# A change to a kernel

A Trainium2 kernel in raw Bass. Each change is traced through the code before it is run; then its result is given, and at the end why.

## The inputs

From the reference program:

~~~python
D_MODEL = 1024
BATCH = 1
SEQ = 128
DEPTH = 2
DEC_BATCH = 1
DEC_SEQ = 1024
PAST_LEN = 256
GRID_W = 64
N_EVEN = (DEPTH + 1) // 2
N_ODD = DEPTH // 2
MOD_CHUNKS = 6
EPS = 1e-6
CONV_DIM = D_MODEL // 2
CONV_W = 3
N_Q_HEADS = 8
N_KV_HEADS = 2
GQA_GROUP = N_Q_HEADS // N_KV_HEADS
HEAD_DIM = (D_MODEL // 2) // N_Q_HEADS
WINDOW = 128
ATTN_BLOCK = 128
ROPE_BASE = 10000.0
AB_IN = 3 * CONV_DIM + (N_Q_HEADS + 2 * N_KV_HEADS) * HEAD_DIM
AB_OUT = CONV_DIM + N_Q_HEADS * HEAD_DIM
GLA_HEADS = 4
GLA_DK = (D_MODEL // 2) // GLA_HEADS
GLA_DV = D_MODEL // GLA_HEADS
GLA_RANK = 16
GLA_GATE_NORM = 16.0
GLA_CHUNK = 64
GLA_IN = 2 * GLA_HEADS * GLA_DK + 2 * GLA_HEADS * GLA_DV + 2 * GLA_RANK
D_FF = 4 * D_MODEL
NEG_INF = -1e30
kernel_name = 'hybrid_diffusion_conv_swa_gla_step'
_drawn_inputs = setup_inputs
def setup_inputs(seed: int = 0) -> dict:
    key = jax.random.key(seed)
    ks = jax.random.split(key, 24)
    f32 = jnp.float32
    def nrm(k, shape, s):
        return jax.random.normal(k, shape, f32) * s
    return {
        'x_prompt': nrm(ks[0], (BATCH, SEQ, D_MODEL), 1.0),
        'x_sample': nrm(ks[1], (DEC_BATCH, DEC_SEQ, D_MODEL), 1.0),
        'cache_k': nrm(ks[2], (DEC_BATCH, N_EVEN, PAST_LEN, N_KV_HEADS, HEAD_DIM), 1.0),
        'cache_v': nrm(ks[3], (DEC_BATCH, N_EVEN, PAST_LEN, N_KV_HEADS, HEAD_DIM), 1.0),
        'state_fwd': nrm(ks[4], (DEC_BATCH, N_ODD, GLA_HEADS, GLA_DK, GLA_DV), 0.5),
        'state_bwd': nrm(ks[5], (DEC_BATCH, N_ODD, GLA_HEADS, GLA_DK, GLA_DV), 0.5),
        'c': nrm(ks[6], (DEC_BATCH, D_MODEL), 1.0),
        'c_ctx': nrm(ks[7], (D_MODEL,), 1.0),
        'mod_w': nrm(ks[8], (DEPTH, D_MODEL, MOD_CHUNKS * D_MODEL), D_MODEL ** -0.5),
        'mod_b': nrm(ks[9], (DEPTH, MOD_CHUNKS * D_MODEL), 0.02),
        'norm_g': 1.0 + nrm(ks[10], (DEPTH, 4, D_MODEL), 0.05),
        'ab_w_in': nrm(ks[11], (N_EVEN, D_MODEL, AB_IN), D_MODEL ** -0.5),
        'conv_w': nrm(ks[12], (N_EVEN, CONV_W, CONV_DIM), CONV_W ** -0.5),
        'attn_sink': nrm(ks[13], (N_EVEN, N_Q_HEADS), 1.0),
        'ab_w_out': nrm(ks[14], (N_EVEN, AB_OUT, D_MODEL), AB_OUT ** -0.5),
        'gla_w_in': nrm(ks[15], (N_ODD, D_MODEL, GLA_IN), D_MODEL ** -0.5),
        'gla_gate_w': nrm(ks[16], (N_ODD, 2, GLA_RANK, GLA_HEADS * GLA_DK), GLA_RANK ** -0.5),
        'gla_gate_b': nrm(ks[17], (N_ODD, 2, GLA_HEADS * GLA_DK), 0.1),
        'gla_norm_g': 1.0 + nrm(ks[18], (N_ODD, GLA_DV), 0.05),
        'gla_w_out': nrm(ks[19], (N_ODD, GLA_HEADS * GLA_DV, D_MODEL), (GLA_HEADS * GLA_DV) ** -0.5),
        'mlp_w1': nrm(ks[20], (DEPTH, D_MODEL, D_FF), D_MODEL ** -0.5),
        'mlp_w2': nrm(ks[21], (DEPTH, D_FF, D_MODEL), D_FF ** -0.5),
    }
def setup_inputs(seed=0):
    import zlib
    import numpy as np
    out = dict(_drawn_inputs(seed))
    spreads = {}
    factors = {'cache_k': 3.552,
     'cache_v': 3.131,
     'state_fwd': 25.86,
     'state_bwd': 29.274,
     'attn_sink': 8.0,
     'gla_norm_g': 8.595}
    for name, (base, spread) in spreads.items():
        noise = np.random.default_rng([zlib.crc32(name.encode()), seed]).standard_normal(out[name].shape)
        drawn = base * np.exp(spread * noise) if base else spread * noise
        out[name] = __import__('jax').numpy.asarray(drawn.astype(out[name].dtype))
    for name, factor in factors.items():
        out[name] = (out[name] * factor).astype(out[name].dtype)
    return out
~~~

## The kernel

This version passes the check below. Parts that the changes do not touch are left out, as marked.

~~~python
from contextlib import ExitStack, contextmanager
import numpy as np
import concourse.bass as bass
from concourse import mybir
ALU = mybir.AluOpType
ACT = mybir.ActivationFunctionType
F32 = mybir.dt.float32
F32R = mybir.dt.float32r
U8 = mybir.dt.uint8
AX_X = mybir.AxisListType.X
P = 128
D = 1024
DC = D // P
TILES = 9
# ... lines 15 to 28 left out
GH = 4
DV = 256
# ... lines 31 to 35 left out
SLOTS = 4
# ... lines 37 to 41 left out
class Tally:
# ... lines 43 to 46 left out
    def last(self, sem, lag=0):
# ... lines 48 to 51 left out
    def next(self, sem, n=1):
        self.n[sem.name] = self.n.get(sem.name, 0) + n
        return self.last(sem)
    add = next
# ... lines 56 to 58 left out
        before = dict(self.n)
# ... lines 60 to 67 left out
def build(nc, io):
    base = 16512
    Q = TILES * D * 4
    RA, RB, RC, RD = (base + i * Q for i in range(4))
    RW = base + 4 * Q
    PANEL = D * 4
    RS = RW + 3 * SLOTS * PANEL
    RK = RS + 9248
    def at(name, shape, dt, offset):
        return nc.alloc_sbuf_tensor_at(name, shape, dt, offset=offset)
    x_in = at("x_in", [P, TILES, D], F32, RB)
    mod_w = [at(f"mod_w{i}", [P, 2 * D], F32, (RA, RC)[i // 4] + 8192 * (i % 4)) for i in range(DC)]
    mod_p = [at(f"mod_p{i}", [P, D], F32, RW + (6 + i) * PANEL) for i in range(MODS)]
    mod_a = at("mod_a", [P, 512], F32, RW + 11 * PANEL)
    mod_r = at("mod_r", [P, 256], F32, RW + 11 * PANEL + 2048)
    csil = at("csil", [P, DC, MOD_ROWS], F32, RW + 11 * PANEL + 3072)
# ... lines 84 to 95 left out
    c_cv = at("c_cv", [P, TOK], F32, RS)
    u_cv = at("u_cv", [P, 1156], F32, RS + 4608)
# ... lines 98 to 112 left out
    gq = at("gq", [P, TILES, GH, P], F32, RD)
    gk = at("gk", [P, TILES, GH, P], F32, RD + Q // 2)
    gv = at("gv", [P, TILES, D], F32, RB)
    bc_f = at("bc_f", [P, TILES, GH, P], F32, RA)
    bc_b = at("bc_b", [P, TILES, GH, P], F32, RC)
    og_s = [at(f"og_s{i}", [P, D], F32, o) for i, o in enumerate((RS + 4608, RW + 11 * PANEL))]
    r_t = at("r_t", [3 * ZR, TOK], F32R, RS)
    relu = [at(f"relu{i}", [P, GN], F32, RS + 1536 * i) for i in range(2)]
    sqr = [at(f"sqr{i}", [P, GN], F32, RS + 3072 + 1536 * i) for i in range(2)]
    h32 = [at(f"h32_{i}", [P, GN], F32, RS + 6144 + 1536 * i) for i in range(2)]
# ... lines 123 to 135 left out
    gate1 = [at("gate10", [P, 2, D], F32, RA + TAIL), at("gate11", [P, 2, D], F32, RC)]
    gate2 = [at("gate20", [P, 2, D], F32, RC + TAIL), at("gate21", [P, 2, D], F32, RA + TAIL)]
    hid = [[pair_of(f"hid{l}{i}", [P, GN], o + TAIL + 3072 * i, o + TAIL + 3072 * i + 1536) for i in range(2)]
           for l, o in ((0, RD), (1, RB))]
    order4 = (0, 2, 1, 3)
    p_raw = [at(f"p_raw{s}", [P, DC, P], F32, RW + 2 * PANEL * order4[s]) for s in range(SLOTS)]
    p_lo = [at(f"p_lo{s}", [P, DC, P], F32R, RW + 2 * PANEL * order4[s]) for s in range(SLOTS)]
    p_hi = [at(f"p_hi{s}", [P, DC, P], F32R, RW + 2 * PANEL * order4[s] + PANEL) for s in range(SLOTS)]
    xn = at("xn", [P, GT, D], F32, RW + 8 * PANEL)
    t_g = at("t_g", [P, D], F32, RW + 11 * PANEL)
    w = RW
    st = [at(f"st{i}", [P, GH, DV], F32, w + 4096 * i) for i in range(2)]
    gap = [at(f"gap{i}", [P, 4, GH * P // 2], F32, o) for i, o in enumerate((w + 8192, w + 12288, w + 36864)[:3])]
    xx = [[at(f"xx{i}{x}", [P, GH, P], F32, w + 16384 + 4096 * i + 2048 * x) for x in range(2)] for i in range(2)]
    og = [at(f"og{i}", [P, D], F32, o) for i, o in enumerate((w + 45056, RS))]
    qh = at("qh", [P, GH, P], F32, w + 24576)
    kh = at("kh", [P, GH, P], F32, w + 26624)
    khn = [at(f"khn{i}", [P, GH, P], F32, w + 28672 + 2048 * i) for i in range(2)]
    att = [at(f"att{i}", [P, GH, P], F32, w + 32768 + 2048 * i) for i in range(2)]
    oo = [at(f"oo{i}", [P, D], F32, o) for i, o in enumerate((w + 36864, w + 32768))]
    tile_at = [w + 40960] + [RA + 18432 + 4096 * i for i in range(4)] + [RC + 18432 + 4096 * i for i in range(4)]
    o_b = [at(f"o_b{i}", [P, D], F32, tile_at[i]) for i in range(TILES)]
    m_hi = [at(f"m_hi{i}", [P, DC, P], F32R, tile_at[i]) for i in range(TILES)]
    m_lo = [at(f"m_lo{i}", [P, DC, P], F32R, RB + 4096 * i) for i in range(TILES)]
    g_x = [at(f"g_x{i}", [P, TOK], F32, o) for i, o in enumerate((w + 32768, RA + 18432))]
    g_l = at("g_l", [P, TOK], F32, w + 37376)
    gw = [at(f"gw{i}", [3 * ZR, GH * P], F32, o) for i, o in enumerate((w + 41984, RK + 3104))]
# ... lines 163 to 168 stand in the diff
    rs4 = at("rs4", [P, TILES, 2, GH], F32, RK + 6304)
    k = RK
    ident = at("ident", [P, P], F32, k)
    ones = at("ones", [P, P], F32, k + 512)
    vec1 = at("vec1", [P, P], F32, k + 1024)
    vec2 = at("vec2", [P, P], F32, k + 1536)
    mods = at("mods", [P, 2, KINDS, DC, 2], F32, k + 2048)
    sink = at("sink", [P, 8], F32, k + 2880)
    eps = at("eps", [P, 1], F32, k + 2912)
    one1 = at("one1", [P, 1], F32, k + 2944)
    junk_n = at("junk_n", [P, D], mybir.dt.bfloat16, k + 3104)
    st_n = at("st_n", [P, 2, 4, 4, TILES], F32, k + 5152)
    assert k + 6592 <= nc.sbuf_usable_end
    rows1 = at("rows1", [P, P], F32, RS)
    rows2 = at("rows2", [P, P], F32, RS + 512)
    rows3 = at("rows3", [2 * DC, P], F32, RS + 1024)
    x_d = io["x_scratch"]
    og_d = io["og_scratch"]
    with ExitStack() as ctx:
        ps = ctx.enter_context(nc.psum_tensor("ps", [P, 8, 512], F32))
        psf = ps[:, :, :].rearrange("p b n -> p (b n)")
        def sem(name):
            return ctx.enter_context(nc.semaphore(name))
        const_in = sem("const_in")
        mod_landed = [sem(f"mod_landed{i}") for i in range(DC)]
        modp_landed = [sem(f"modp_landed{i}") for i in range(MODS)]
        modp_used = sem("modp_used")
# ... lines 196 to 269 left out
        gw_lo = sem("gw_lo")
        g_ln = sem("g_ln")
        g_neg = sem("g_neg")
        g_sum = sem("g_sum")
        d_ready = sem("d_ready")
        e_ready = sem("e_ready")
        xt_ready = sem("xt_ready")
        gram_ready = sem("gram_ready")
        gram_taken = sem("gram_taken")
        diag_ready = sem("diag_ready")
        khn_t = sem("khn_t")
        khn_ready = sem("khn_ready")
        ob_ready = sem("ob_ready")
        ob_taken = sem("ob_taken")
        upd_ready = sem("upd_ready")
        st_ready = sem("st_ready")
        st_in = sem("st_in")
        stf_in = sem("stf_in")
        st_out = sem("st_out")
        o_ready = sem("o_ready")
        o_sum = sem("o_sum")
        o_sq = sem("o_sq")
        o_rcp = sem("o_rcp")
        o_gate = sem("o_gate")
        o_nrm = sem("o_nrm")
        ot_ready = sem("ot_ready")
        gm_hi = sem("gm_hi")
# ... lines 297 to 302 stand in the diff
        ek_ready = sem("ek_ready")
        k0_ready = sem("k0_ready")
        block = ctx.enter_context(nc.Block())
        N_CONST = 6
        O_BANK, TURN_BANK, ROWS_BANK, ROPE_BANK, KC_BANK = 3, 3, 2, 7, 5
        ROUNDS = 2 * KINDS - 2
        LATE = ROUNDS * DC
        IN_PANELS = 2 + 4 + 3 * CC
        UNITS = IN_PANELS * GROUPS
        CONV_UNIT = 6 * GROUPS
        PAIRS = 4 * TILES
        FIRST_USED = DC
        TURN_RING = (5, 6, 7, 3)
        RING = len(TURN_RING)
        TURN_MODS, COND_BANK = 4, 4
        PIECES = 2 * GROUPS
        MIXED = [(g, part) for g in range(GROUPS) for part in (1, 0)]
        MIX_CHUNKS = tuple(range(CC, DC)) + tuple(range(CC))
        OUT_SLOTS = ((0, 1, 2), (3, 0, 1), (2, 0, 1))
        OUT_ORDER = ((0, 1, 2), (1, 2, 0), (1, 2, 0))
        OUT_USES = [sum(s.count(i) for s in OUT_SLOTS) for i in range(GT + 1)]
        TURNS = [0] + list(range(TILES - 1, 0, -1))
        NL = len(LEVELS)
        WIDE = 1
        FINE = NL - WIDE
        def updates_done(n):
            return n if n < TILES else TILES - 1 + 2 * (n - TILES + 1)
# ... lines 330 to 336 left out
        def s_bank(u):
            return psf[:, (4 + 2 * u) * 512:(6 + 2 * u) * 512]
# ... lines 339 to 364 left out
        def acc(t):
            return psf[:, 0:2 * 512] if t == GT else psf[:, (2 + 2 * t) * 512:(4 + 2 * t) * 512]
# ... lines 367 to 380 left out
        def z_step(q, step):
            i, s = divmod(q - step - Z_FIRST, 4)
            return i if s == 0 and 0 <= i < 2 * GH else None
# ... lines 384 to 394 left out
        def _(sp):
# ... lines 396 to 506 left out
                def down(f):
                    feed([(0, P, 0, DC, w2[f])])
                for g in range(GROUPS):
                    n = UNROLLED[layer][g]
                    for f in range(n):
                        up(f)
                        if g or f:
                            down((f - 1) % NF)
                    with T.loop(sp, (NF - n) // 2, [(pan_used, 4)]) as i:
                        for f in range(2):
                            up(i * 2 + (n + f))
                            down(i * 2 + (n + f - 1))
                down(NF - 1)
            out_panels(0, 4)
            mlp_panels(0)
            gla = io["gla_w_in"][0]
            feed([(0, P, ZR * j, ZR * (j + 1), gla[:, GLA_IN - ZR:].rearrange("(k p) n -> p k n", p=P)) for j in range(3)])
            for f in range(8):
                feed([(0, P, 0, DC, columns(gla[:, 0:3 * D], f))])
            for q in range(2 * OP_PANELS):
                c, part = q % DC, 1 if value_panels(q) else 2
                feed([(0, P, 0, DC, gla[P * c:P * (c + 1), part * D:(part + 1) * D].rearrange("p (c n) -> p c n", n=P))])
            sp.wait_ge(g_sum, 2 * GH)
            sp.dma_start(masks[:], io["c_masks"]).then_inc(mask_in, 16)
            sp.wait_ge(acc_done[GT - 1], ACC_AFTER_GLA_IN)
            sp.dma_start(st[1][:], io["state_bwd"][0, 0].rearrange("h k v -> k h v")).then_inc(st_in, 16)
            sp.wait_ge(st_out, 16)
# ... lines 534 to 539 stand in the diff
            sp.wait_ge(gla_free, 1)
            feed(out_rows(1, 0))
            feed(out_rows(1, 1))
            sp.wait_ge(upd_ready, updates_done(2 * (TILES - 1)))
            feed(out_rows(1, 2))
            sp.wait_ge(o_ready, 2 * (TILES - 1))
            sp.wait_ge(st_out, 32)
            out_panels(1, 3)
            mlp_panels(1)
            half = D // 2
            for t, c, done, value in ((6, slice(0, D), pool_sum, 1), (7, slice(0, D), x_new, 34), (8, slice(half, D), x_new, 35),
                                      (8, slice(0, half), pool_sum, 2)):
                sp.wait_ge(done, value)
                sp.dma_start(io["y_sample"][0, P * (t - 1):P * t, c], xt[1][:, t, c]).then_inc(y_last, 16)
            sp.wait_ge(y_last, 64)
        def closing(tile):
            return [("q0", tile, 0)] if tile else []
        def key_order():
            return [tile for tile in TURNS if tile < TILES - 1]
        def factor_order():
            out = []
            for a, tile in enumerate(TURNS):
                for level in range(NL):
                    if LEVELS[level] > 1:
                        out.append(("S", tile, level))
                    out.append(("M", tile, level))
                    if level == 1 and a:
                        out += closing(TURNS[a - 1])
# ... lines 568 to 571 left out
            return out + closing(TURNS[-1])
        factor_at = {x: i for i, x in enumerate(factor_order())}
        FACTORS = len(factor_at)
        def gap_order():
            out = []
            for a, tile in enumerate(TURNS):
                for level in range(NL):
                    out.append(("g", tile, level))
                    if level == 3 and a and TURNS[a - 1] in key_order():
                        out.append(("k0", TURNS[a - 1], 0))
                if tile:
                    out.append(("q1", tile, 0))
            out.append(("k0", TURNS[-1], 0))
# ... lines 585 to 597 left out
        def factor(m):
            return ps[:, E_BANK[m % 2], :].rearrange("p (h n) -> p h n", h=GH)
        def by_parity(m, s):
            return m[:, :, :].rearrange("p (m s) n -> p m s n", s=2)[:, :, s, :]
        def turned_o(s):
            return psf[:, 0:2 * 512].rearrange("p (m s n) -> p m s n", s=2, n=P)[:, :, s, :]
        def pool_gla(pool):
            pool.wait_ge(g_sum, 2 * GH)
            pool.wait_ge(pan_used, SLOTS + FEEDS_TO_GLA - 2)
            gaps = gap_order()
            def scale_keys(tile):
                n = key_order().index(tile)
                pool.wait_ge(ek_ready, n + 1)
                pool.wait_ge(gram_ready, 8 * (TURNS.index(tile) + 1))
                nc.gpsimd.tensor_tensor(gk[:, tile], gk[:, tile], ek[:], ALU.mult).then_inc(k0_ready, 1)
            for r, (kind, tile, level) in enumerate(gaps):
                if kind == "g" and level == 6 and TURNS.index(tile) and TURNS[TURNS.index(tile) - 1] in key_order():
                    scale_keys(TURNS[TURNS.index(tile) - 1])
# ... lines 616 to 618 left out
                if kind in ("k0", "q1"):
                    b = bc_b if kind == "q1" else bc_f
                    ref = tot_b[:, tile].unsqueeze(2) if kind == "q1" else b[:, tile, :, P - 1:P]
                    nc.gpsimd.tensor_tensor(plain(out), b[:, tile], ref.broadcast_to([P, GH, P]), ALU.subtract).then_inc(d_ready, 1)
# ... lines 623 to 634 left out
            scale_keys(TURNS[-1])
        @block.gpsimd
        def _(pool):
# ... lines 638 to 644 left out
            for tile in range(TILES):
# ... lines 646 to 650 left out
                nc.gpsimd.tensor_tensor(oo[tile % 2][:], o_b[tile][:], og[tile % 2][:], ALU.mult).then_inc(o_gate, 1)
                pool.wait_ge(o_gate, tile + 1)
                pool.wait_ge(o_rcp, tile + 1)
                x = oo[tile % 2][:].rearrange("p (h v) -> p h v", h=GH)
                nc.gpsimd.tensor_tensor(x, x, rs4[:, tile, 1, :].unsqueeze(2).broadcast_to([P, GH, DV]), ALU.mult).then_inc(o_nrm, 1)
# ... lines 656 to 667 left out
            nc.gpsimd.tensor_tensor(x, x, xn[:, 0, :], ALU.add).then_inc(pool_sum, 1)
            pool.wait_ge(y_scaled, 3)
            x = xt[1][:, TILES - 1, 0:D // 2]
            nc.gpsimd.tensor_tensor(x, x, xn[:, GT - 1, 0:D // 2], ALU.add).then_inc(pool_sum, 1)
        @block.scalar
        def _(act):
# ... lines 674 to 690 left out
            def turn_take(bank, g, layer, kind, c, hi=None):
# ... lines 692 to 696 left out
                for out in ([h32[n % 2][:]] if hi is None else [h32[n % 2][:], hi]):
                    for lo, up, cond in conds(g):
                        last = nc.scalar.activation(out[:, lo * P:up * P], ps[:, bank, lo * P:up * P], ACT.Identity,
                                                    bias=mods[:, layer, kind, c, cond:cond + 1],
                                                    scale=mods[:, layer, kind + 1, c, cond:cond + 1])
                last.then_inc(tr_read, 1)
            def panel_split_hi(s, pieces=1, width=P):
                act.wait_ge(pan_in[s], T.next(pan_in[s], 16 * pieces))
                nc.scalar.activation(p_hi[s][:, :, 0:width], p_raw[s][:, :, 0:width], ACT.Copy).then_inc(pan_hi, 1)
            def first_square(g):
                for t in range(GT):
# ... lines 708 to 710 left out
                    own(nc.scalar.activation(junk_n[:], x_in[:, i, :], ACT.Square, scale=1.0 / 32,
# ... lines 712 to 714 left out
            def late_rows(q):
# ... lines 716 to 718 left out
                nc.scalar.activation(mod_r[:], ps[:, ROWS_BANK, 0:256], ACT.Copy).then_inc(mod_rows, 1)
            def unit_take(u):
# ... lines 721 to 725 left out
                if p < 6:
                    dst = k_t[:, cols] if p == 0 else v_t[:, cols] if p == 1 else q_t[:, p - 2, cols]
                    nc.scalar.activation(dst, src, ACT.Copy, scale=1.0 if p < 2 else HD ** -0.5).then_inc(unit_read[b], 1)
                    return
                i, part = divmod(p - 6, 3)
                if part == 1:
# ... lines 732 to 735 left out
                    if n == 0:
                        nc.scalar.activation(u_cv[:, 1:P + 1], ps[:, b, 0:P], ACT.Copy)
                        nc.scalar.activation(u_cv[:, P + 3:GN + 3], ps[:, b, P:GN], ACT.Copy).then_inc(unit_read[b], 1)
                    else:
                        nc.scalar.activation(u_cv[:, GN * n + 3:GN * (n + 1) + 3], src, ACT.Copy).then_inc(unit_read[b], 1)
# ... lines 741 to 745 left out
                nc.scalar.activation(c_cv[:, cols], src, ACT.Copy).then_inc(unit_read[b], 1)
# ... lines 747 to 750 left out
            nc.scalar.activation(mod_a[:], ps[:, ROWS_BANK, :], ACT.Copy).then_inc(mod_rows, 1)
# ... lines 752 to 774 left out
            def turned_weights(p):
                n = pair_width(p)
                for u in range(2):
                    act.wait_ge(pt_ready, 2 * p + u + 1)
                    last = nc.scalar.activation(wide(weights(p)[1][u])[:, 0:n], s_bank(u)[:, 0:n], ACT.Copy)
                last.then_inc(pt_a, 1)
            def output_take(p):
                b, j = divmod(p, 4)
                act.wait_ge(pv_ready, p + 1)
                nc.scalar.activation(q_t[:, j, b * P:(b + 1) * P], ps[:, O_BANK, 2 * P:3 * P], ACT.Copy).then_inc(ao_taken, 1)
            def mixed_hi(i):
                g, part = MIXED[i]
                cols = slice(GN * g, GN * (g + 1))
                if part == 0:
                    act.wait_ge(conv_m, GROUPS * (CC - 1) + g + 1)
                    act.wait_ge(cache_out, 32)
                    nc.scalar.activation(conv_hi[:, :, cols], conv_f[:, :, cols], ACT.Copy).then_inc(mix_hi, 1)
                else:
                    if g:
                        act.wait_ge(ao_taken, PAIRS)
                    nc.scalar.activation(at_hi[g][:], q_t[:, :, cols], ACT.Copy).then_inc(mix_hi, 1)
# ... lines 796 to 800 left out
            for u in range(UNITS):
# ... lines 802 to 819 left out
                if 6 <= u < 9:
                    act.wait_ge(v_turned, u - 5)
                    nc.scalar.activation(v_n[:, GT * (u - 6):GT * (u - 5), :],
                                         ps[:, ROPE_BANK, 0:GN].rearrange("p (t n) -> p t n", t=GT), ACT.Copy).then_inc(v_read, 1)
                if u == 16:
                    act.wait_ge(kc_turned, 1)
                    nc.scalar.activation(kc_t[:], ps[:, KC_BANK, 0:2 * P], ACT.Copy)
                    nc.scalar.activation(k_out[:], ps[:, KC_BANK, 2 * P:3 * P], ACT.Copy).then_inc(kc_read, 1)
# ... lines 828 to 831 left out
            def post_square(layer, part, g, t):
# ... lines 833 to 835 left out
                own(nc.scalar.activation(junk_n[:], acc(slot), ACT.Square, scale=1.0 / 32, accum_out=st_n[:, layer, 2 * part, 0, i:i + 1]))
                nc.scalar.activation(st_n[:, layer, 2 * part, 1, i:i + 1], st_n[:, layer, 2 * part, 0, i:i + 1], ACT.Sqrt,
                                     bias=eps[:, 0:1]).then_inc(post_root, 1)
            def pre_square(layer, part, g):
                for t in range(GT):
# ... lines 841 to 845 left out
                    own(nc.scalar.activation(junk_n[:], xt[layer][:, i, :], ACT.Square, scale=1.0 / 32,
# ... lines 847 to 849 left out
            def gate_take(dst, bank, q):
                act.wait_ge(gate_done, T.next(gate_done))
                nc.scalar.activation(dst[:, q // 2, 512 * (q % 2):512 * (q % 2 + 1)], ps[:, bank, :], ACT.Copy).then_inc(gate_read, 1)
# ... lines 853 to 878 left out
            def up_take(layer, i):
# ... lines 880 to 883 left out
                T.add(up_read[b])
# ... lines 885 to 932 left out
            T.add(up_read[0])
            T.add(up_read[1])
# ... lines 935 to 937 left out
            def part_take(out, func=ACT.Copy, **kw):
# ... lines 939 to 945 left out
                T.add(part_read[b])
                return b
            def qk_take(p, n):
                if p == 0:
# ... lines 950 to 952 left out
                    nc.scalar.activation(r_t[:, GN * n:GN * (n + 1)], ps[0:3 * ZR, b, 0:GN], ACT.Copy).then_inc(r_hi, 1)
                    T.add(part_read[b])
                else:
                    dst, scale = (gq, P ** -0.5) if p < 5 else (gk, 1.0)
                    part_take(dst[:, 3 * n:3 * n + 3, (p - 1) % 4, :], scale=scale)
# ... lines 958 to 982 left out
            def v_take(g):
                for t in range(GT):
                    act.wait_ge(acc_done[t], T.next(acc_done[t]))
                    nc.scalar.activation(gv[:, 3 * g + t, :], acc(t), ACT.Copy).then_inc(acc_read[t], 1)
                    T.add(acc_read[t])
# ... lines 988 to 1005 left out
            def z_exp(i):
                act.wait_ge(g_neg, i + 1)
                nc.scalar.activation(g_l[:], g_l[:], ACT.Exp).then_inc(act_own, 1)
                T.add(act_own)
# ... lines 1010 to 1012 left out
            for t in range(GT):
                T.add(acc_read[t], OUT_USES[t] + GROUPS)
# ... lines 1015 to 1018 left out
            for q in range(2 * OP_PANELS):
# ... lines 1020 to 1023 left out
                if q == Z_FIRST - 4:
                    act.wait_ge(gla_in, 96)
                    for d in range(2):
                        nc.scalar.activation(gw_h[d][2 * ZR:3 * ZR, :], gw[d][2 * ZR:3 * ZR, :], ACT.Copy)
                        nc.scalar.activation(gw_r[d][0:2 * ZR, :], gw[d][0:2 * ZR, :], ACT.Copy).then_inc(gw_hi, 1)
# ... lines 1029 to 1039 left out
            def decays():
                act.wait_ge(g_sum, 2 * GH)
                nc.scalar.activation(dec[:, 0:TILES, :], bc_f[:, :, :, P - 1], ACT.Exp, scale=1 / GATE_NORM)
                nc.scalar.activation(dec[:, TILES:2 * TILES, :], tot_b[:], ACT.Exp, scale=1 / GATE_NORM).then_inc(dec_ready, 1)
            def exp_factor(kind, tile, level=0):
# ... lines 1045 to 1051 left out
                if kind in ("k1", "q0"):
                    nc.scalar.activation(out, (bc_b if kind == "k1" else bc_f)[:, tile], ACT.Exp, scale=s).then_inc(e_ready, 1)
                elif kind == "q1":
                    r = gap_at[(kind, tile, 0)]
                    act.wait_ge(d_ready, r + 1)
                    nc.scalar.activation(out, plain(gap_of(r)), ACT.Exp, scale=-s).then_inc(e_ready, 1)
                else:
# ... lines 1059 to 1062 left out
                    y = out.rearrange("p h (b s n) -> p s (h b) n", s=2, n=n)
                    nc.scalar.activation(y, x.rearrange("p s (b n) -> p s b n", n=n), ACT.Exp,
                                         scale=-s if kind == "S" else s).then_inc(e_ready, 1)
            def exp_keys(tile):
                n, r = key_order().index(tile), gap_at[("k0", tile, 0)]
                if n == 0:
                    for i in range(2):
                        act.wait_ge(og_out[i], 16 * ((TILES + 1 - i) // 2))
                else:
                    act.wait_ge(k0_ready, n)
                act.wait_ge(d_ready, r + 1)
                nc.scalar.activation(ek[:], plain(gap_of(r)), ACT.Exp, scale=-1 / GATE_NORM).then_inc(ek_ready, 1)
            def place_wide(a, level):
                n = LEVELS[level]
                bank = (8 * a + 1 + level) % 2
                act.wait_ge(gram_ready, 8 * a + 2 + level)
                act.wait_ge(diag_ready, a + 1)
                x = ps[:, bank, :].rearrange("p (h n) -> p h n", h=GH)
                for b in range(P // n):
                    rows, c = slice(n * b, n * (b + 1)), n * (b + 1 - 2 * (b % 2))
                    last = nc.scalar.activation(att[a % 2][rows, :, c:c + n], x[rows, :, c:c + n], ACT.Copy)
                last.then_inc(wide_placed, 1)
            turns = [0]
            def turn_take_k(bank):
                n = turns[0]
                turns[0] += 1
                act.wait_ge(khn_t, n + 1)
# ... lines 1090 to 1095 stand in the diff
            for a, tile in enumerate(TURNS):
                for level in range(NL):
                    if LEVELS[level] > 1:
                        exp_factor("S", tile, level)
                    exp_factor("M", tile, level)
                    if level == 0:
                        if a >= 2:
                            act.wait_ge(ob_ready, a - 1)
                        act.wait_ge(gram_ready, 8 * a + 1)
                        nc.scalar.activation(att[a % 2][:].rearrange("p h n -> p (h n)"), ps[:, 0, :], ACT.Copy,
                                             scale=2.0).then_inc(diag_ready, 1)
                    if level == 0 and a:
                        turn_take_k(3)
                    if level == 1 and a:
                        for x in closing(TURNS[a - 1]):
                            exp_factor(*x)
                    if level == 2:
                        place_wide(a, 0)
                        if tile != 1:
                            exp_factor("k1", tile)
                    if level == 3 and a and TURNS[a - 1] in key_order():
                        exp_keys(TURNS[a - 1])
                    if level == 3 and a == 0:
                        decays()
# ... lines 1120 to 1125 stand in the diff
                    exp_factor("q1", tile)
            exp_keys(TURNS[-1])
            for x in closing(TURNS[-1]):
                exp_factor(*x)
            act.wait_ge(xt_ready, FACTORS)
            act.sem_inc(gla_free, 1)
            turn_take_k(2)
            turn_take_k(7)
            o_take(TILES - 1)
            def load_og(tile):
                if tile >= 2:
                    act.wait_ge(o_gate, tile - 1)
                act.dma_start(og[tile % 2][:], og_d[tile]).then_inc(og_in[tile % 2], 16)
            def head_norm(tile):
                if tile:
                    act.wait_ge(o_sum, tile)
                for h in range(GH):
                    last = nc.scalar.activation(junk_n[:, h * DV:(h + 1) * DV], o_b[tile][:, h * DV:(h + 1) * DV], ACT.Square,
                                                accum_out=rs4[:, tile, 0, h:h + 1])
                own(last)
                nc.scalar.activation(rs4[:, tile, 1, :], rs4[:, tile, 0, :], ACT.Sqrt, bias=eps[:, 0:1],
                                     scale=1.0 / DV).then_inc(o_sq, 1)
            def gated_hi(tile):
                act.wait_ge(ot_ready, tile + 1)
                for s in range(2):
                    last = nc.scalar.activation(by_parity(m_hi[tile], s), turned_o(s), ACT.Copy, scale=vec2[:, 72 + s:73 + s])
                last.then_inc(gm_hi, 1)
            for tile in range(TILES):
# ... lines 1154 to 1160 left out
                if tile == 1:
                    act.wait_ge(st_ready, TILES - 1 + 2)
                    act.dma_start(io["new_state_fwd"][0, 0].rearrange("h k v -> k h v"), st[1][:]).then_inc(st_out, 16)
# ... lines 1164 to 1172 left out
        def _(dve):
# ... lines 1174 to 1182 left out
            T.add(sq_ready, 2)
# ... lines 1184 to 1187 left out
            def first_scale(g):
                for t in range(GT):
# ... lines 1190 to 1193 left out
                    V.tensor_scalar(x_in[:, i, :], x_in[:, i, :], r, None, ALU.mult).then_inc(xn_ready, 1)
            turned = [0]
            def turn_split(h, c, hi_made=False):
# ... lines 1197 to 1199 left out
                if not hi_made:
                    own(V.tensor_scalar(h[0][:, c, :], h32[n % 2][:], 1.0, None, ALU.mult))
# ... lines 1202 to 1216 left out
            own(V.tensor_tensor(m0, ps[:, TURN_MODS, :].rearrange("p (i j r) -> p j i r", i=4, j=4)[:, :, :, 0:2], m0, ALU.add))
            def weigh(layer, kind, norm, plus):
                g = vec2[:, 32 * layer + 8 * norm:32 * layer + 8 * (norm + 1)].unsqueeze(2).broadcast_to([P, DC, 2])
                return V.scalar_tensor_tensor(out=mods[:, layer, kind], in0=mods[:, layer, kind], scalar=plus, in1=g,
                                              op0=ALU.add, op1=ALU.mult)
# ... lines 1222 to 1230 left out
            def late_add(q):
# ... lines 1232 to 1235 left out
                V.tensor_tensor(m, x, m, ALU.add).then_inc(mod_added, 1)
            def rope(r):
# ... lines 1238 to 1241 left out
                V.tensor_tensor(rt2[:], ps[:, ROPE_BANK, :], sinT[:, cols], ALU.mult).then_inc(rope_read, 1)
                own(V.tensor_tensor(x, x, cosT[:, cols], ALU.mult))
                dve.wait_ge(rope_read, r + 1)
                V.tensor_tensor(x, x, rt2[:], ALU.add).then_inc(rope_done, 1)
                dve.wait_ge(rope_done, r + 1)
            def conv(u):
# ... lines 1248 to 1250 left out
                if part == 1:
                    for v in (u, u - GROUPS):
                        dve.wait_ge(*reads(v))
                    for d0, s0, m in ([(1, 0, P), (P + 3, P, GN - P)] if n == 0 else [(GN * n + 3, GN * n, GN)]):
                        last = V.tensor_tensor(u_cv[:, d0:d0 + m], u_cv[:, d0:d0 + m], c_cv[:, s0:s0 + m], ALU.mult)
                    last.then_inc(conv_u, 1)
                    if n == 2:
                        dve.wait_ge(conv_u, GROUPS * (i + 1))
                        own(V.tensor_scalar(y_cv[:], u_cv[:, 0:1154], w[0], None, ALU.mult))
                        own(V.scalar_tensor_tensor(out=y_cv[:], in0=u_cv[:, 1:1155], scalar=w[1], in1=y_cv[:],
                                                   op0=ALU.mult, op1=ALU.add))
                        V.scalar_tensor_tensor(out=y_cv[:], in0=u_cv[:, 2:1156], scalar=w[2], in1=y_cv[:],
                                               op0=ALU.mult, op1=ALU.add).then_inc(conv_y, 1)
                        dve.wait_ge(conv_y, i + 1)
                if part == 2:
                    dve.wait_ge(*reads(u))
                    if n == 0:
                        V.tensor_tensor(conv_f[:, i, 0:P], y_cv[:, 0:P], c_cv[:, 0:P], ALU.mult)
                        V.tensor_tensor(conv_f[:, i, P:GN], y_cv[:, P + 2:GN + 2], c_cv[:, P:GN], ALU.mult).then_inc(conv_m, 1)
                    else:
                        V.tensor_tensor(conv_f[:, i, cols], y_cv[:, GN * n + 2:GN * (n + 1) + 2], c_cv[:, cols],
                                        ALU.mult).then_inc(conv_m, 1)
            def maxima(p):
# ... lines 1274 to 1276 left out
                for u in range(2):
                    last = None
                    for i, tile in enumerate(own_tiles(b)):
                        if b and tile != b:
                            cols = s_bank(u)[:, (i + 2) * P:(i + 3) * P]
                            last = V.tensor_tensor(cols, cols, band[:, tile - b + 1, :], ALU.add)
# ... lines 1283 to 1286 left out
                    V.tensor_scalar(x[:, 1, u:u + 1], x[:, 0, u:u + 1], sink[:, head:head + 1], -1.0, ALU.max,
                                    ALU.mult).then_inc(s_max, 1)
            def normalise(p):
                x, n = smx[:, p % 2], pair_width(p)
                for u in range(2):
                    dve.wait_ge(s_exp, 2 * p + u + 1)
                    own(V.tensor_tensor(x[:, 2, u:u + 1], x[:, 2, u:u + 1], x[:, 3, u:u + 1], ALU.add))
                    own(V.reciprocal(x[:, 0, u:u + 1], x[:, 2, u:u + 1]))
                    pr = wide(weights(p)[0][u])[:, 0:n]
                    V.tensor_scalar(pr, pr, x[:, 0, u:u + 1], None, ALU.mult).then_inc(s_norm, 1)
# ... lines 1297 to 1339 left out
            def post_add(layer, part, g, t):
# ... lines 1341 to 1347 left out
                V.scalar_tensor_tensor(out=t_g[:], in0=acc(slot), scalar=r, in1=gate, op0=ALU.mult,
                                       op1=ALU.mult).then_inc(acc_read[slot], 1)
# ... lines 1350 to 1353 left out
                V.tensor_tensor(x, x, t_g[:], ALU.add).then_inc(x_new, 1)
            def pre_scale(layer, part, g):
                if turned[0]:
                    dve.wait_ge(tr_done, turned[0])
                for t in range(GT):
# ... lines 1359 to 1362 left out
                    V.tensor_scalar(xn[:, t, :], xt[layer][:, i, :], r, None, ALU.mult).then_inc(xn_ready, 1)
# ... lines 1364 to 1382 left out
            def up_split(layer, i):
                b = i % 2
                dve.wait_ge(up_read[b], T.next(up_read[b]))
                V.tensor_tensor(sqr[b][:], relu[b][:], relu[b][:], ALU.mult).then_inc(sq_ready, 1)
# ... lines 1387 to 1430 left out
            for b in range(2):
                T.add(up_read[b])
# ... lines 1433 to 1452 left out
            for t in range(GT):
                T.add(acc_read[t], 2 * GROUPS)
# ... lines 1455 to 1458 left out
            def z_neg(i):
# ... lines 1460 to 1462 left out
                V.scalar_tensor_tensor(out=g_l[:], in0=x, scalar=-1.0, in1=x, op0=ALU.mult, op1=ALU.min).then_inc(g_neg, 1)
            def z_scan(i, tiles):
                d, h = i // GH, i % GH
# ... lines 1466 to 1471 left out
                for tile in tiles:
                    g = x[:, tile * P:(tile + 1) * P]
                    if d == 0:
                        last = V.tensor_tensor_scan(bc_f[:, tile, h, :], ones[:], g, 0.0, ALU.mult, ALU.add)
                    else:
                        last = V.tensor_tensor_scan(bc_b[:, tile, h, 1:P], ones[:, 0:P - 1], g[:, 0:P - 1], 0.0,
                                                    ALU.mult, ALU.add)
                if tiles[-1] < TILES - 1:
                    return
                if d:
                    own(last)
                    last = V.tensor_tensor(tot_b[:, :, h:h + 1], bc_b[:, :, h, P - 1:P],
                                           x[:].rearrange("p (t n) -> p t n", n=P)[:, :, P - 1:P], ALU.add)
# ... lines 1485 to 1499 left out
            dve.wait_ge(g_sum, 2 * GH)
            dve.wait_ge(acc_done[GT - 1], ACC_AFTER_GLA_IN)
            def scale(kind, tile, level=0):
                m = factor_at[(kind, tile, level)]
                a = TURNS.index(tile)
# ... lines 1505 to 1508 left out
                        if reader > 0:
                            dve.wait_ge(gram_ready, reader + 1)
                    out, x = xx[level % 2][0 if kind == "S" else 1][:], (gk if kind == "S" else gq)[:, tile]
                elif kind == "k1":
                    if a:
                        dve.wait_ge(khn_t, a)
                    out, x = kh[:], gk[:, tile]
                elif kind == "q1":
                    if a > 1:
                        dve.wait_ge(ob_ready, a)
                    out, x = qh[:], gq[:, tile]
                else:
                    dve.wait_ge(gram_ready, 8 * (a + 1))
                    out = x = gq[:, tile]
                V.tensor_tensor(out, x, factor(m), ALU.mult).then_inc(xt_ready, 1)
            def place(a, level):
                dve.wait_ge(gram_ready, 8 * a + 2 + level)
                if level == WIDE:
                    dve.wait_ge(wide_placed, WIDE * (a + 1))
                    dve.wait_ge(mask_in, 16)
                else:
                    dve.wait_ge(gram_taken, FINE * a + level - WIDE)
                V.copy_predicated(att[a % 2][:], masks[:, level, :].bitcast(mybir.dt.int32).unsqueeze(1).broadcast_to([P, GH, P]),
                                  ps[:, (8 * a + 1 + level) % 2, :].rearrange("p (h n) -> p h n", h=GH)).then_inc(gram_taken, 1)
            steps_done = [0]
            def state_step(d, tile):
                dve.wait_ge(upd_ready, steps_done[0] + 1)
# ... lines 1536 to 1547 stand in the diff
                for level in range(NL):
                    if LEVELS[level] > 1:
                        scale("S", tile, level)
                    scale("M", tile, level)
                    if level > WIDE:
                        place(a, level - 1)
                    elif level == 0 and a:
                        place(a - 1, NL - 1)
                    if level == 1 and a:
                        for x in closing(TURNS[a - 1]):
                            scale(*x)
                    if level == 2 and tile != 1:
                        scale("k1", tile)
                if a:
                    dve.wait_ge(ob_ready, a)
                    if a == 1:
                        dve.wait_ge(dec_ready, 1)
                    if a == 2:
                        dve.wait_ge(st_in, 16)
                    state_step(1, TURNS[a - 1])
                if tile:
                    scale("q1", tile)
            place(TILES - 1, NL - 1)
            for x in closing(TURNS[-1]):
                scale(*x)
            def root_inverse(tile):
                dve.wait_ge(o_sq, tile + 1)
                V.reciprocal(rs4[:, tile, 1, :], rs4[:, tile, 1, :]).then_inc(o_rcp, 1)
            def forward_step(tile, pair):
# ... lines 1577 to 1581 left out
                if tile == 0:
                    cols = slice(2 * DV * pair, 2 * DV * (pair + 1))
                    V.tensor_copy(st[1][:].rearrange("p h v -> p (h v)")[:, cols],
                                  psf[:, 5 * 512 + 2 * DV * pair:5 * 512 + 2 * DV * (pair + 1)]).then_inc(st_ready, 1)
                    return
                if tile > 1:
                    dve.wait_ge(st_ready, TILES - 1 + n - 1)
                for h in heads:
                    last = V.scalar_tensor_tensor(out=st[0][:, h, :], in0=st[0][:, h, :], scalar=dec[:, tile, h:h + 1],
                                                  in1=psf[:, 5 * 512 + DV * h:5 * 512 + DV * (h + 1)],
                                                  op0=ALU.mult, op1=ALU.add)
                last.then_inc(st_ready, 1)
            def gated_lo(tile):
                dve.wait_ge(gm_hi, tile + 1)
                for s in range(2):
                    last = V.scalar_tensor_tensor(out=by_parity(m_lo[tile], s), in0=turned_o(s), scalar=vec2[:, 72 + s:73 + s],
                                                  in1=by_parity(m_hi[tile], s).bitcast(F32), op0=ALU.mult, op1=ALU.subtract)
# ... lines 1599 to 1601 left out
            for tile in range(TILES):
# ... lines 1603 to 1608 left out
                if tile:
                    dve.wait_ge(o_ready, 2 * tile)
                    V.tensor_tensor(o_b[tile][:], psf[:, 3 * 512:5 * 512], o_b[tile][:], ALU.add).then_inc(o_sum, 1)
# ... lines 1612 to 1623 left out
            for t in range(GT):
# ... lines 1625 to 1628 left out
                for c in (slice(0, D),) if t < 2 else (slice(0, half), slice(half, D)):
                    V.scalar_tensor_tensor(out=xn[:, t, c], in0=acc(t)[:, c], scalar=r, in1=gate2[1][:, 1, c], op0=ALU.mult,
                                           op1=ALU.mult).then_inc(y_scaled, 1)
                if t == 1:
                    dve.wait_ge(y_scaled, 2)
                    x = xt[1][:, i, :]
                    V.tensor_tensor(x, x, xn[:, t, :], ALU.add).then_inc(x_new, 1)
            dve.wait_ge(y_scaled, 4)
            x = xt[1][:, TILES - 1, half:D]
            V.tensor_tensor(x, x, xn[:, GT - 1, half:D], ALU.add).then_inc(x_new, 1)
        @block.tensor
        def _(pe):
# ... lines 1641 to 1850 left out
            def turn_chunk(bank, c):
# ... lines 1852 to 1858 left out
                T.add(tr_read)
                banks[bank] = (tr_read, T.last(tr_read))
            def gate_chunk(bank, layer, kind, q):
# ... lines 1862 to 1867 left out
                T.add(gate_read)
# ... lines 1869 to 1987 left out
            def z_project(i, parts):
                d, h = i // GH, i % GH
# ... lines 1990 to 2008 left out
            def turn_k(x, bank):
                turns[0] += 1
                for h in range(GH):
                    last = turn(ps[:, bank, h * P:(h + 1) * P], x[:, h, :])
                last.then_inc(khn_t, 1)
            def update(n, tile, pair):
                if pair == 0:
                    pe.wait_ge(khn_ready, n + 1)
                    if n:
                        pe.wait_ge(st_ready, n)
                for h in range(2 * pair, 2 * pair + 2):
                    last = M.matmul(psf[:, 5 * 512 + DV * h:5 * 512 + DV * (h + 1)], khn[n % 2][:, h, :],
                                    gv[:, tile, DV * h:DV * (h + 1)], start=True, stop=True)
                if pair:
                    last.then_inc(upd_ready, 1)
            def forward_update(tile, pair):
# ... lines 2025 to 2027 left out
                pe.wait_ge(st_ready, n if tile == 0 else TILES - 1 + 2 * (tile - 1) + pair + 1)
                for h in range(2 * pair, 2 * pair + 2):
                    last = M.matmul(psf[:, 5 * 512 + DV * h:5 * 512 + DV * (h + 1)], khn[n % 2][:, h, :],
                                    gv[:, tile, DV * h:DV * (h + 1)], start=True, stop=True)
                last.then_inc(upd_ready, 1)
            def gram(a, i, stationary, moving):
# ... lines 2034 to 2041 left out
                for h in range(GH):
                    last = M.matmul(ps[:, i % 2, h * P:(h + 1) * P], stationary[:, h, :], moving[:, h, :], start=True, stop=True)
                last.then_inc(gram_ready, 1)
            def att_out(a, h0, h1):
                tile = TURNS[a]
                if h0 == 0:
# ... lines 2048 to 2052 left out
                    if a == 1:
                        pe.wait_ge(st_in, 16)
                    if a >= 2:
                        pe.wait_ge(st_ready, a)
                for h in range(h0, h1):
                    o = psf[:, 3 * 512 + DV * h:3 * 512 + DV * (h + 1)]
                    last = M.matmul(o, att[a % 2][:, h, :], gv[:, tile, DV * h:DV * (h + 1)], start=True, stop=(tile == 0))
                    if tile:
                        last = M.matmul(o, qh[:, h, :], st[1][:, h, :], start=False, stop=True)
                if h1 == GH:
                    last.then_inc(ob_ready, 1)
            for a, tile in enumerate(TURNS):
                gram(a, 0, gk[:, tile], gq[:, tile])
                for level in range(NL):
# ... lines 2067 to 2069 left out
                    if level < 2 and a:
                        update(a - 1, TURNS[a - 1], level)
# ... lines 2072 to 2088 left out
            def from_state(tile, pair):
# ... lines 2090 to 2093 left out
                else:
                    pe.wait_ge(o_sum, tile - 1)
                    pe.wait_ge(st_ready, TILES - 1 + 2 * (tile - 1) + pair + 1)
                for h in range(2 * pair, 2 * pair + 2):
                    last = M.matmul(psf[:, 3 * 512 + DV * h:3 * 512 + DV * (h + 1)], gq[:, tile, h, :], st[0][:, h, :],
                                    start=True, stop=True)
                last.then_inc(o_ready, 1)
            def turn_o(tile):
# ... lines 2102 to 2106 left out
                for c in range(DC):
                    last = turn(psf[:, c * P:(c + 1) * P], oo[tile % 2][:, c * P:(c + 1) * P])
# ... lines 2109 to 2112 left out
            att_out(TILES - 1, 2, GH)
# ... lines 2114 to 2123 left out
            pe.wait_ge(st_ready, TILES - 1 + 2 * (TILES - 1))
# ... lines 2125 to 2152 left out
_OUTS = [("y_prompt", (1, P, D)), ("y_sample", (1, LAT, D)), ("new_cache_k", (1, 1, P, 2, HD)),
         ("new_cache_v", (1, 1, P, 2, HD)), ("new_state_fwd", (1, 1, GH, P, DV)), ("new_state_bwd", (1, 1, GH, P, DV))]
# ... lines 2155 to 2169 left out
~~~

## The check

Each version is built for the chip and then run in the instruction-level simulator with its race detector on. The run must end, and the outputs must be finite and agree with the reference within bounds. A version can fail by a data race, a semaphore race, a deadlock, NaN or inf, wrong values, a read of memory that it has not written, or a refusal by the build. The simulator fills memory that was never written with NaN and refuses most reads of bytes that still belong to an earlier tile.

## Change 1, to the kernel above

~~~diff
--- before.py
+++ after.py
@@ -163,6 +163,7 @@
     gw_r = [at(f"gw_r{i}", [3 * ZR, GH * P], F32R, o) for i, o in enumerate((w + 41984, RK + 3104))]
     gw_h = [at(f"gw_h{i}", [3 * ZR, GH * P], F32R, w + 37376 + 2048 * i) for i in range(2)]
     ek = at("ek", [P, GH, P], F32, RS + 4608)
+    st_s = at("st_s", [P, GH, DV], F32, RW + 11 * PANEL)
     masks = at("masks", [P, len(LEVELS), P], F32, RS)
     tot_b = at("tot_b", [P, TILES, GH], F32, RS + 8704)
     dec = at("dec", [P, 2 * TILES, GH], F32, RS + 8864)
@@ -297,6 +298,7 @@
         gm_lo = sem("gm_lo")
         dec_ready = sem("dec_ready")
         gla_free = sem("gla_free")
+        st_scaled = sem("st_scaled")
         y_scaled = sem("y_scaled")
         pool_sum = sem("pool_sum")
         wide_placed = sem("wide_placed")
@@ -534,6 +536,7 @@
             sp.dma_start(st[0][:], io["state_fwd"][0, 0].rearrange("h k v -> k h v")).then_inc(stf_in, 16)
             for i in range(2):
                 sp.wait_ge(og_out[i], 16 * ((TILES + 1 - i) // 2))
+            sp.wait_ge(st_ready, TILES - 1)
             sp.dma_start(og[0][:], og_d[0]).then_inc(og_in[0], 16)
             sp.wait_ge(gram_taken, FINE * TILES)
             sp.dma_start(og[1][:], og_d[1]).then_inc(og_in[1], 16)
@@ -1090,6 +1093,15 @@
                 if n >= 2:
                     act.wait_ge(upd_ready, updates_done(n - 1))
                 nc.scalar.activation(khn[n % 2][:].rearrange("p h n -> p (h n)"), ps[:, bank, :], ACT.Copy).then_inc(khn_ready, 1)
+            def scale_state(a):
+                act.wait_ge(st_ready, a)
+                if a == 1:
+                    act.wait_ge(st_in, 16)
+                    act.wait_ge(dec_ready, 1)
+                for h in range(GH):
+                    last = nc.scalar.activation(st_s[:, h, :], st[1][:, h, :], ACT.Copy,
+                                                scale=dec[:, TILES + TURNS[a], h:h + 1])
+                last.then_inc(st_scaled, 1)
             def o_take(a):
                 act.wait_ge(ob_ready, a + 1)
                 nc.scalar.activation(o_b[TURNS[a]][:], psf[:, 3 * 512:5 * 512], ACT.Copy).then_inc(ob_taken, 1)
@@ -1120,6 +1132,8 @@
                     if level == 2 and a == 2:
                         act.wait_ge(st_ready, 1)
                         act.dma_start(io["new_state_bwd"][0, 0].rearrange("h k v -> k h v"), st[0][:]).then_inc(st_out, 16)
+                    if level == 6 and a > 1:
+                        scale_state(a - 1)
                     if level == 6 and a:
                         o_take(a - 1)
                 if tile:
@@ -1536,12 +1550,9 @@
                 if tile == 0:
                     V.tensor_copy(st[0][:].rearrange("p h v -> p (h v)"), psf[:, 5 * 512:7 * 512]).then_inc(st_ready, 1)
                 else:
-                    for h in range(GH):
-                        last = V.scalar_tensor_tensor(out=st[1][:, h, :], in0=st[1][:, h, :],
-                                                      scalar=dec[:, TILES * d + tile, h:h + 1],
-                                                      in1=psf[:, 5 * 512 + DV * h:5 * 512 + DV * (h + 1)],
-                                                      op0=ALU.mult, op1=ALU.add)
-                    last.then_inc(st_ready, 1)
+                    dve.wait_ge(st_scaled, steps_done[0])
+                    flat_st = [x[:].rearrange("p h v -> p (h v)") for x in (st[1], st_s)]
+                    V.tensor_tensor(flat_st[0], psf[:, 5 * 512:7 * 512], flat_st[1], ALU.add).then_inc(st_ready, 1)
                 steps_done[0] += 1
                 dve.wait_ge(st_ready, steps_done[0])
             for a, tile in enumerate(TURNS):
~~~

### Trace

1. The diff, hunk by hunk.
   - Hunk 1 adds `st_s`, [P, 4, 256] F32, 4096 bytes per partition at `RW + 11 * PANEL`.
   - Hunk 2 adds the semaphore `st_scaled`.
   - Hunk 3 makes SP wait for `st_ready >= TILES - 1` before the `og[0]` load.
   - Hunk 4 adds `scale_state` on ScalarE: reads `st[1]` and `dec`, writes `st_s`, increments `st_scaled`.
   - Hunk 5 calls `scale_state(a - 1)` at level 6 for a > 1, ahead of `o_take`.
   - Hunk 6 replaces four fused per-head multiply-adds on VectorE by a wait on `st_scaled` and one add of PSUM banks 5 and 6 to `st_s`.

2. Where `st_s` lies. `PANEL` is 4096, so it covers w+45056 to w+49152, and `RS` begins at w+49152. Printed neighbours in the GLA phase: `xx` w+16384 to 24576, `qh` 24576, `kh` 26624, `khn` 28672 to 32768, `att` 32768 to 36864, `gap[2]` and `oo[0]` 36864 to 40960, `o_b[0]` 40960 to 45056. `gw` and `gw_r` end at w+44032, and `xn` ends exactly at w+45056. The names sharing the bytes are `mod_a`, `mod_r`, `csil`, `t_g`, `og_s[1]` and `og[0]`. No new SBUF extent is taken.

3. Is `og_s[1]` still being stored when `st_s` is first written? The first call is a = 2, level 6. ScalarE has earlier, at a = 1, level 3, run `exp_keys(TURNS[0])`. `key_order()` starts with tile 0, so n = 0 and the loop waits for `og_out[0] >= 80` and `og_out[1] >= 64`. These are the full totals of five and four DMAs, the same totals SP waits for before loading `og`. The full multiple of 16 means the data has moved, as the Trainium skill's DMA page says. The old contents are finished with. `t_g` is written and read by VectorE in layer 0's block, ahead of VectorE's first `st_ready` increment; `scale_state(1)` waits for `st_ready >= 1`, so that use is ordered too. The `mod_*` and `csil` names belong to the opening phase.

4. Can the `og[0]` load overwrite a live `st_s`? SP previously issued it directly after the `og_out` waits. Now it also waits for `st_ready >= 8`. The backward steps run at a = 1 to 8, each incrementing once, so value 8 is the completion of the last add that reads `st_s`. That add itself waited for the last ScalarE write. Both the last write and the last read precede the DMA, and forward increments come later from the same engine. The overlap is closed.

5. Counts by hand, with TURNS = 0, 8, 7, 6, 5, 4, 3, 2, 1.
   - a = 1: `state_step(1, 0)` takes the copy branch into `st[0]`, no `st_scaled` wait, `st_ready` = 1, `steps_done` = 1.
   - a = 2: `scale_state(1)` waits `st_ready >= 1`, uses `dec[:, 9 + 8]`, `st_scaled` = 1. `state_step(1, 8)` waits `upd_ready >= 2` and `st_scaled >= 1`; the removed code used `dec[:, 9 * 1 + 8]`. Same column.
   - a = 5: `scale_state(4)` uses tile 5, waits `st_ready >= 4`; the step waits `st_scaled >= 4`.
   - a = 8: `scale_state(7)` uses tile 2, waits `st_ready >= 7`; the step waits `st_scaled >= 7` and leaves `st_ready` = 8.
   Seven scalings meet seven waits, and tile 1 gets no backward step in either version.

6. Is `st_s` or `st[1]` rewritten while still read? `scale_state(2)` waits `st_ready >= 2`, the completion of the add that read the first `st_s`. That same value says the new `st[1]` is in place. In the other direction VectorE writes `st[1]` only after `st_scaled`, hence after ScalarE's reads. The TensorE reader `att_out(a - 1)` is covered by the kept `dve.wait_ge(ob_ready, a)`. The increment sits on the fourth of four activations, on an engine whose queue the Trainium skill's PSUM page calls strict FIFO; the neighbouring multi-piece writes such as `place_wide` count the same way. No gap results.

7. First reads. `st[1]` arrives by DMA from `state_bwd`; `scale_state(1)` waits `st_in >= 16`. `dec` is written by ScalarE itself in `decays()` at a = 0, level 3, and the call waits `dec_ready >= 1`, which answers the same-engine read of a just-written scale operand. Every element of `st_s` is written by the four heads, 4 × 256 = 1024, and the add reads 1024.

8. Could ScalarE and VectorE wait on each other? At iteration a, level 6, ScalarE needs `st_ready >= a - 1`, which VectorE gives at the end of iteration a - 1. For a = 2 ScalarE already waited for `st_ready >= 1` at level 2. VectorE's step at the end of iteration a needs `st_scaled` from level 6 of that iteration. ScalarE's path there uses factors and grams of iteration a and a `khn_t` raised in iteration a - 1, which do not need VectorE's current step. The call also stands before `o_take(a - 1)`, adding no dependence on `ob_ready`. PE's `att_out` needs `st_ready` of the previous step only. No cycle closes.

9. Does the delayed SP load starve somebody? After it SP's next wait is `gram_taken >= FINE * TILES`, met only by the final `place` after a = 8, so everything behind was already that late. The `st[1]` and `st[0]` loads are issued ahead of the new wait. `og[0]` is first consumed in the final per-tile loop. The queue still drains.

10. Operand legality. The add has one PSUM input (2 banks, 4096 bytes), one SBUF input and an SBUF output, all F32 [P, 1024]. The Trainium skill allows VectorE one tensor input from PSUM. The removed tile 0 sibling `V.tensor_copy` still reads the same two-bank span. PE rewrites banks 5 and 6 in `update(n)` only after `st_ready >= n`, unchanged. The ScalarE Copy takes a [P, 1] scale, as `gated_hi` does. The semaphore total cannot be formed from the printed lines; growth is one.

11. Values. The old result was st × dec + update; the new one forms the fp32 product on ScalarE and then adds the update. Copy is filler in every table set by the skill's ScalarE page, and only rounding can differ.

12. Weighing. The riskiest new access is the write of `st_s` over the bytes of `og_s[1]` and `og[0]`. The `og_out` waits in the first `exp_keys` close its front, and `sp.wait_ge(st_ready, TILES - 1)` closes its end. Nothing found fails, so the forecast is a pass, with remaining doubt in unseen users of those bytes.

Verdict before the run: it passes the check (chance of passing: 90 in 100).

### Result

The version passed the check.

## Why change 1 passed

A near version failed with a data race:

~~~text
RaceCondition: Single-core race (core 0)
WRITE(st_s_222) without proper synchronization with prior op READ(masks_223) which is DVE instruction #1473, but this WRITE is only synchronized with DVE instructions through #1471.
Prior Instruction I-8429 : DVE CopyPredicated wait:S[gram_taken]>=15 out=[dt.float32@att0_181_set:[[512, 128], [1, 512]]] in=[dt.int32@masks_223_set+512:[[896, 128], [0, 4], [1, 128]], dt.float32@ps_set+512:[[4096, 128], [1, 512]]]  update:S[gram_taken]++1
[cut]
~~~

From that version to this one:

~~~diff
--- before.py
+++ after.py
@@ -164,5 +164,5 @@
     gw_h = [at(f"gw_h{i}", [3 * ZR, GH * P], F32R, w + 37376 + 2048 * i) for i in range(2)]
     ek = at("ek", [P, GH, P], F32, RS + 4608)
-    st_s = at("st_s", [P, GH, DV], F32, RS)
+    st_s = at("st_s", [P, GH, DV], F32, RW + 11 * PANEL)
     masks = at("masks", [P, len(LEVELS), P], F32, RS)
     tot_b = at("tot_b", [P, TILES, GH], F32, RS + 8704)
@@ -537,4 +537,5 @@
             for i in range(2):
                 sp.wait_ge(og_out[i], 16 * ((TILES + 1 - i) // 2))
+            sp.wait_ge(st_ready, TILES - 1)
             sp.dma_start(og[0][:], og_d[0]).then_inc(og_in[0], 16)
             sp.wait_ge(gram_taken, FINE * TILES)
~~~

The danger was the bytes chosen for `st_s`. At `RW + 11 * PANEL` it shares them with `og_s[1]` and `og[0]`. The first `exp_keys`, at a = 1, waits for `og_out` 80 and 64, so the stores out of `og_s` are complete before `scale_state(1)` writes at a = 2. At the other end, `sp.wait_ge(st_ready, TILES - 1)` holds the `og[0]` load until the eighth backward step, whose add is the last read of `st_s`. Between those points `st_scaled` and `st_ready` alternate the ScalarE write and the VectorE read.

The near version put `st_s` at `RS`, on top of `masks`. Its message names a `CopyPredicated` reading `masks` with `gram_taken>=15`. With `FINE` = 6 that is 6a + level - 1 at a = 2, level 4. ScalarE's write was ordered only through DVE #1471, while the mask read is #1473. A wait alone would not have saved it: the masks are loaded once and used through the last turn, so their contents would be lost as well. Moving the buffer removes that pair. The added SP wait covers the conflict that the new address brings with `og[0]`; the new address without that wait was not run. The deciding rule is in the code and the message: names sharing bytes need ordered, non-overlapping lifetimes.

On a chip. No chip run of this version is shown, and a pass in the simulator leaves that open.

The trace in hindsight. The forecast was right. Steps 3 and 4 decided it: the `og_out` totals 80 and 64 before the first write, and `st_ready` 8 before the `og[0]` load. Step 5's seven scalings, and the columns for tiles 8, 5 and 2, recount correctly. Step 10 is false in "The removed tile 0 sibling `V.tensor_copy`": that copy is kept, and only the four-head loop is removed. Step 8's account of ScalarE's path rests partly on the left-out lines of `exp_factor`; the pass settles that no deadlock arises in the simulated run. The pass also settles the doubts over the semaphore total and over unseen users of the bytes, as far as the build and the race detector go.

To carry over. When a change adds a scratch buffer at a fixed address, list every name on those bytes and check that the last use before it and the first write after it are ordered. Data loaded once and read throughout, such as `masks` here, cannot share the space with a buffer that is written between its load and its last read.
